# A change to a kernel

A Trainium2 kernel in raw Bass. Each change is traced through the code before it is run; then its result is given, and at the end why.

## The inputs

From the reference program:

~~~python
D_MODEL = 1024
BATCH = 1
SEQ = 256
DEPTH = 2
HEAD_DIM = 64
N_SB_HEADS = 8
N_MOBA_HEADS = 8
N_ATT_HEADS = N_SB_HEADS + N_MOBA_HEADS
ATT_W = N_ATT_HEADS * HEAD_DIM
SB_QBLOCK = 128
MOBA_BLOCK = 256
MOBA_TOPK = 3
MOBA_QBLOCK = 32
N_RET_HEADS = 4
RET_DK = D_MODEL // N_RET_HEADS
RET_DV = 2 * RET_DK
RET_QK_W = N_RET_HEADS * RET_DK
RET_V_W = N_RET_HEADS * RET_DV
RET_CHUNK = 128
D_FF = -(-8 * D_MODEL // 768) * 256
ROPE_THETA = 10000.0
NORM_EPS = 1e-6
GN_EPS = 1e-5
NEG = -1e30
N_EVEN = (DEPTH + 1) // 2
N_ODD = DEPTH // 2
CONV_WIDTH = 512
CONV_GROUPS = 8
CONV_K = 3
MLA_HEADS = 8
MLA_Q_LORA = 256
MLA_KV_LORA = 128
MLA_NOPE = 64
MLA_ROPE = 32
MLA_V = 64
MLA_QK = MLA_NOPE + MLA_ROPE
DIL_PATTERNS = ((128, 1), (512, 4), (2048, 16))
DIL_GROUPS = len(DIL_PATTERNS)
DIL_HEADS = 8
DIL_HEAD_DIM = 64
DIL_WIDTH = DIL_HEADS * DIL_HEAD_DIM
N_BRANCH = 3
Q_BLOCK = 128
EPS = 1e-6
SPLIT_POINTS = tuple(int(v) for v in np.cumsum(SPLIT_SIZES)[:-1])
def setup_inputs(seed=0):
    out = dict(first_inputs(seed))
    for name, value in second_inputs(seed + 1).items():
        if name != "x":
            out[name + "_2"] = value
    return out
def setup_inputs(seed=0):
    import zlib
    import numpy as np
    out = dict(_drawn_inputs(seed))
    spreads = {}
    factors = {'norm_g_2': 2.719,
     'b_gate_2': 2.784,
     'conv_b_2': 6.39,
     'q_a_norm_g_2': 8.0,
     'kv_a_norm_g_2': 8.0,
     'mla_q_norm_g_2': 8.0,
     'mla_k_norm_g_2': 8.0,
     'dil_q_norm_g_2': 8.0,
     'dil_k_norm_g_2': 8.0}
    for name, (base, spread) in spreads.items():
        noise = np.random.default_rng([zlib.crc32(name.encode()), seed]).standard_normal(out[name].shape)
        drawn = base * np.exp(spread * noise) if base else spread * noise
        out[name] = jnp.asarray(drawn.astype(out[name].dtype))
    for name, factor in factors.items():
        out[name] = (out[name] * factor).astype(out[name].dtype)
    return out
~~~

## The kernel

This version passes the check below. Parts that the changes do not touch are left out, as marked.

~~~python
from contextlib import ExitStack
import numpy as np
import concourse.bass as bass
from concourse import mybir
D = 1024
T = 256
P = 128
KT = D // P
HD = 64
D_FF = 2816
FT = D_FF // P
EPS = 1e-6
# ... lines 13 to 52 left out
N_COLS = C_HYB + LAYERS2 * LC
# ... lines 54 to 59 left out
SLOPES = [2.0 ** (-8.0 * (n + 1) / 24) for n in range(24)]
# ... lines 61 to 100 left out
        self.eng, self.sem, self.n = eng, sem, 0
# ... lines 102 to 105 left out
    def wait(self, n=None):
# ... lines 107 to 113 left out
def build(nc, a, out):
# ... lines 115 to 121 left out
    with ctx:
        def sb(name, shape, dt=fp32, stack=ctx):
            return stack.enter_context(nc.sbuf_tensor(name, shape, dt))
        def sem(name):
            return ctx.enter_context(nc.semaphore(name))
# ... lines 127 to 129 left out
        slopes = sb("slopes", [P, 24])
# ... lines 131 to 136 left out
        cols = sb("cols", [P, N_COLS])
# ... lines 138 to 141 left out
        ident = sb("ident", [P, P])
        ones = sb("ones", [P, P])
        mark = sb("mark", [P, HYB_S])
        cmask = sb("cmask", [P, 384])
        G = ctx.enter_context(nc.psum_tensor("G", [P, 2, 512], fp32))
        S = ctx.enter_context(nc.psum_tensor("S", [P, 3, 512], fp32))
        Tp = ctx.enter_context(nc.psum_tensor("Tp", [P, 2, 512], fp32))
        O = ctx.enter_context(nc.psum_tensor("O", [P, 512], fp32))
# ... lines 150 to 152 left out
        cs = sb("cs", [P, 1024], stack=first)
# ... lines 154 to 169 left out
        usum = sb("usum", [P, P], stack=att)
        sbm = sb("sbm", [P, 384], stack=att)
        mcos = sb("mcos", [P, T], stack=att)
        msin = sb("msin", [P, T], stack=att)
# ... lines 174 to 245 left out
        sq2 = ExitStack()
        sb("o2_gap", [P, 8], stack=sq2)
        for n, t in (("o2_dist", [P, 1024]), ("o2_bones", [P, P]), ("o2_lcs", [P, 2, 2, 16]),
                     ("o2_rows", [P, LAYERS2, 2, 96]), ("o2_dqk", [P, 24, T]), ("o2_dv", [P, 2, 1536])):
            sb(n, t, stack=sq2)
        qks = sb("qks", [P, 2, 2, 8 * 96], stack=sq2)
        sq2.close()
        w_raw = [sem(f"w_raw{i}") for i in range(4)]
        w_hi, w_lo = sem("w_hi"), sem("w_lo")
        blk_done = sem("blk_done")
        tok_done = sem("tok_done")
        slot_free = [sem(f"slot_free{i}") for i in range(4)]
        sq_ready = sem("sq_ready")
        sq_summed = sem("sq_summed")
        ss_done = sem("ss_done")
        ln_done = sem("ln_done")
        rstd_ready = sem("rstd_ready")
        t_ready = sem("t_ready")
        hi_ready = sem("hi_ready")
        h_ready = sem("h_ready")
        s_done, s_free = sem("s_done"), sem("s_free")
        t_done, t_free = sem("t_done"), sem("t_free")
        o_done, o_free = sem("o_done"), sem("o_free")
        o_hi = sem("o_hi")
        in_c, in_ones = sem("in_c"), sem("in_ones")
        in_x, in_cols, in_const, in_att = sem("in_x"), sem("in_cols"), sem("in_const"), sem("in_att")
        in_ret, in_hyb, in_small = sem("in_ret"), sem("in_hyb"), sem("in_small")
        ada_first = [sem(f"ada_first{i}") for i in range(8)]
        ada_raw = [sem(f"ada_raw{i}") for i in range(ADA_SLOTS)]
        ada_done = sem("ada_done")
        rows_done, rows_copied = sem("rows_done"), sem("rows_copied")
# ... lines 277 to 282 stand in the diff
        ah_hi, ah_ready = sem("ah_hi"), sem("ah_ready")
        r_sc, r_pt, r_o, r_of = sem("r_sc"), sem("r_pt"), sem("r_o"), sem("r_of")
        r_c, r_sq, r_norm, r_y, r_hi, r_lo = (sem(n) for n in ("r_c", "r_sq", "r_norm", "r_y", "r_hi", "r_lo"))
        c_ready, cn_ready = sem("c_ready"), sem("cn_ready")
        qk_in, qk_sq, qk_ss, qk_rs, qk_ready = (sem(n) for n in ("qk_in", "qk_sq", "qk_ss", "qk_rs", "qk_ready"))
        d_sq, d_rs, d_norm = sem("d_sq"), sem("d_rs"), sem("d_norm")
        mj_ready = sem("mj_ready")
        bias_ready = sem("bias_ready")
        weights_ready = sem("weights_ready")
        tanh_ready = sem("tanh_ready")
        a_ready = sem("a_ready")
        y_hi, y_lo = sem("y_hi"), sem("y_lo")
        half_done = sem("half_done")
        m_ready, m_hi, m_lo = sem("m_ready"), sem("m_hi"), sem("m_lo")
        lcol_ready = sem("lcol_ready")
        gain0_ready = sem("gain0_ready")
        u_hi, u_lo = sem("u_hi"), sem("u_lo")
        sqf_ready, sqf_summed = sem("sqf_ready"), sem("sqf_summed")
        ra_ready, mf_ready, mf_root = sem("ra_ready"), sem("mf_ready"), sem("mf_root")
        cs_scaled, csq_ready, z_ready = sem("cs_scaled"), sem("csq_ready"), sem("z_ready")
        dve_own, act_own, pool_own = sem("dve_own"), sem("act_own"), sem("pool_own")
        stored = sem("stored")
        def gslot(g):
            return G[:, g % 2, 0:T]
        def entry_gain(l, k):
            c = C_HYB + LC + L_NORM + k
            return cols[:, c:c + 1] if l else gain0[:, k:k + 1]
        def first_tile(b):
            return gslot(b) if b < 2 else S[:, b - 2, 0:T]
        def att_out(p):
            return O[:, 0:T] if p < 5 else S[:, p - 5, 0:T]
        def taken(g, r4=0):
            return g // 4 + 1 + r4
# ... lines 316 to 332 stand in the diff
                    sp_.dma_start(raw[:, s, :], a["w"][t * 4 + s]).then_inc(w_raw[s], 16)
            for m in range(1, KT, 2):
                for g in (G_END - KT + m - 1, G_END - KT + m):
                    sp_.wait_ge(slot_free[g % 4], taken(g))
                sp_.dma_start(out[:, m - 1:m + 1, :], x[:, m - 1:m + 1, :]).then_inc(stored, 16)
            sp_.wait_ge(stored, 16 * KT // 2)
        @block.gpsimd
        def _(pool):
            pool.wait_ge(ada_first[7], 16)
            for r in range(ADA_LATER):
                if r >= ADA_SLOTS:
                    pool.wait_ge(ada_done, r - ADA_SLOTS + 1)
                pool.dma_start(aw[:, r % ADA_SLOTS, :], a["ada"][16 + r]).then_inc(ada_raw[r % ADA_SLOTS], 16)
            pool.wait_ge(t_ready, 33)
            pool.dma_start(bones[:, :], a["bones"]).then_inc(in_hyb, 16)
            pool.dma_start(dist[:, :], a["dist"]).then_inc(in_hyb, 16)
            pool.dma_start(lcs[:, :, :, :], a["lcs"]).then_inc(in_hyb, 16)
            pool.dma_start(rows[:, :, :, :], a["rows"]).then_inc(in_hyb, 16)
            pool.wait_ge(in_hyb, 64)
            with pool.Fori(0, LAYERS2) as l:
                for j in range(24):
                    head, grp = j // 3, ORDER[j % 3]
                    k = j - 3
                    pool.wait_ge(s_free, L1_S + l * HYB_S + (score_uses(8 + k // 3) - 2 + k % 3 if j >= 3 else 0))
                    c = 8 * grp + head
                    w = DIST[grp].stop - DIST[grp].start
                    pool.tensor_tensor(bias[:, DIST[grp]], dist[:, DIST[grp]], slopes[:, c:c + 1].broadcast_to([P, w]),
                                       ALU.mult).then_inc(bias_ready, 1)
        @block.tensor
        def _(pe):
            def run(b, g, n_out, k_of, moving, b4=0, g4=0, each_k=None, half=None):
# ... lines 364 to 413 left out
            def run_tokens(b, g, j, b4=0, g4=0, by_parity=False):
                for jj, tt in {0: ((0, 0), (0, 1)), 1: ((1, 0), (1, 1)), 2: ((2, 0),), 3: ((3, 0), (2, 1), (3, 1))}[j]:
                    slot = (b + jj) % 4
                    o = G[:, (g + tt) % 2, :]
# ... lines 418 to 424 left out
                        if by_parity:
                            hh, hl = even_odd(h[:, k, 0:T])[:, tt, :], even_odd(h[:, k, T:2 * T])[:, tt, :]
                        else:
                            hh, hl = h[:, k, tt * P:(tt + 1) * P], h[:, k, T + tt * P:T + (tt + 1) * P]
                        wh, wl = whi[:, slot, kk * 512:(kk + 1) * 512], wlo[:, slot, kk * 512:(kk + 1) * 512]
                        pe.matmul(o, hh, wh, start=(k == 0), stop=False)
                        pe.matmul(o, hl, wh, start=False, stop=False)
                        ins = pe.matmul(o, hh, wl, start=False, stop=(k == KT - 1))
                    if tt == 1:
                        ins.then_inc(blk_done, 1)
                    elif jj == 3:
                        ins.then_inc(tok_done, 1)
            def run_two(b, g, base, b4=0, g4=0, src=None, ready=None):
                src = h if src is None else src
                hi_, lo_ = (hi_ready, h_ready) if ready is None else ready
                o = [gslot(g), gslot(g + 1)]
                for n in range(2):
                    pe.wait_ge(slot_free[(g + n - 2) % 4], taken(g + n - 2) + g4)
                pe.wait_ge(w_lo, b + 2 + 4 * b4)
                for k in range(KT):
                    pe.wait_ge(hi_, base + k + 1)
                    for n in range(2):
                        slot = (b + n) % 4
                        for w in (whi, wlo):
                            pe.matmul(o[n], w[:, slot, k * P:(k + 1) * P], src[:, k, 0:T], start=(k == 0 and w is whi),
                                      stop=False)
                for n in range(2):
                    for k in range(KT):
                        if n == 0:
                            pe.wait_ge(lo_, base + k + 1)
# ... lines 455 to 464 stand in the diff
                        pe.wait_ge(h_ready, k + 1)
                    if k == 0:
                        pe.wait_ge(w_lo, n + 1)
                    o = first_tile(n)
                    wh, wl = whi[:, n, k * P:(k + 1) * P], wlo[:, n, k * P:(k + 1) * P]
                    pe.matmul(o, wh, h[:, k, 0:T], start=(k == 0), stop=False)
                    pe.matmul(o, wh, h[:, k, T:2 * T], start=False, stop=False)
                    ins = pe.matmul(o, wl, h[:, k, 0:T], start=False, stop=(k == KT - 1))
                    if k == KT - 1:
                        ins.then_inc(blk_done, 1)
            def keep_busy(n, bank):
                for _ in range(n):
                    pe.matmul(bank[:, 0:P], ones[:, :], ones[:, :], start=True, stop=True)
            def sum_squares(base, k):
                pe.wait_ge(sq_ready, base + k + 1)
                ins = pe.matmul(S[:, 2, 0:T], ones[:, :], sq[:, k, :], start=(k == 0), stop=(k == KT - 1))
                if k == KT - 1:
                    ins.then_inc(ss_done, 1)
            def sum_of_squares(n):
                pe.wait_ge(sq_summed, n)
                pe.matmul(S[:, 2, 0:T], ones[:, :], sq[:, 0, :], start=True, stop=False)
                keep_busy(2, S[:, 0, :])
                pe.wait_ge(sq_ready, 8 * n + KT)
                pe.matmul(S[:, 2, 0:T], ones[:, :], sq[:, KT - 1, :], start=False, stop=True).then_inc(ss_done, 1)
                keep_busy(8, S[:, 0, :])
            def ada_rows(half, vec):
                if half:
                    pe.wait_ge(rows_copied, vec + 1)
                for kk in range(2):
                    q = 4 * half + 2 * vec + kk
                    pe.wait_ge(ada_first[q], 16)
                    for j in range(4):
                        ins = pe.matmul(Tp[32 * j:32 * j + 32, vec, :], silcb[:, 4 * kk + j, :],
                                        adaw[:, 2 * q + j // 2, 512 * (j % 2):512 * (j % 2) + 512],
                                        start=(kk == 0), stop=(kk == 1))
                ins.then_inc(rows_done, 1)
            def ada_cols(half, vec):
                pe.wait_ge(rows_copied, 2 * half + vec + 1)
                if half:
                    pe.wait_ge(vec_ready, vec + 1)
                elif vec:
                    pe.wait_ge(ln_done, 1)
                to = S[:, 2, :] if vec else O
                for m in range(4):
                    ins = pe.matmul(to[:, m:m + 1], adrow[:, vec, m * P:(m + 1) * P], ones[:, 0:1], start=True, stop=True)
                ins.then_inc(cols_done, 1)
            def of_h(m, k):
                return h[:, k, :]
            s_ring, t_ring, o_ring = Ring(3), Ring(2), Ring(1)
            def use_s():
                slot, freed, _ = s_ring.next()
                if not (isinstance(freed, int) and freed == 0):
                    pe.wait_ge(s_free, freed)
                return slot
            def use_t():
                slot, freed, _ = t_ring.next()
                if not (isinstance(freed, int) and freed == 0):
                    pe.wait_ge(t_free, freed)
                return slot
            def pv_head(odd, parts, ready, bank=None):
                to = O if bank is None else bank
                if not odd and bank is None:
                    _, freed, _ = o_ring.next()
                    if not (isinstance(freed, int) and freed == 0):
                        pe.wait_ge(o_free, freed)
                pe.wait_ge(*ready)
                o = 64 * odd
                for n, (v0, v1, p_) in enumerate(parts):
                    pe.matmul(to[o:o + 64, 0:T], v0, p_[:, 0:T], start=(n == 0), stop=False)
                    ins = pe.matmul(to[o:o + 64, P:T], v1, p_[:, T:384], start=False,
                                    stop=(n == len(parts) - 1))
                if odd:
                    ins.then_inc(o_done, 1)
            def transposes_p(src):
                slot = use_t()
                for j in range(3):
# ... lines 541 to 559 stand in the diff
                slot = use_s()
                t, o = hh // 2, 64 * (hh % 2)
                kk, qq = sqk[o:o + 64, 4 + t, :], sqk[o:o + 64, t, :]
                pe.matmul(S[:, slot, 0:T], kk[:, 0:P], qq, start=True, stop=True)
                pe.matmul(S[:, slot, T:384], kk[:, P:T], qq[:, P:T], start=True, stop=True).then_inc(s_done, 1)
            def sb_sums(hh):
                slot = use_s()
                pe.wait_ge(sb_sp, hh // 4 + 1)
                pe.matmul(S[:, slot, T:384], usum[:, :], sp[:, hh, T:384], start=True, stop=True)
                pe.matmul(S[:, slot, 0:T], usum[:, :], sp[:, hh, 0:T], start=True, stop=False)
                pe.matmul(S[:, slot, P:T], ones[:, :], sp[:, hh, T:384], start=False, stop=True).then_inc(s_done, 1)
            def sb_pair(p):
                if p == 0:
                    for g in range(20, 24):
                        pe.wait_ge(slot_free[g % 4], taken(g))
                else:
                    pe.wait_ge(s_free, L1_S)
                for hh in (2 * p, 2 * p + 1):
                    c = 64 * hh
                    pv_head(hh % 2, [(vtok[:, 0, c:c + 64], vtok[:, 1, c:c + 64], zs[:, hh, :])], (sb_a, hh + 1),
                            S[:, p - 1, :] if p else None)
            def moba_scores(i0):
                slots = [use_s(), use_s()]
                for c0, c1, q0, k1 in ((0, P, 0, P), (P, 384, P, T)):
                    for half in range(2):
                        for e in range(2):
                            g, o = (i0 + e) // 4, 32 * ((i0 + e) % 4)
                            q, kk = mro[o:o + 32, 2 * half + g, q0:q0 + P], mro[o:o + 32, 4 + 2 * half + g, 0:k1]
                            ins = pe.matmul(S[:, slots[e], c0:c1], q, kk, start=(half == 0), stop=(half == 1))
                            if c0 and half:
                                ins.then_inc(s_done, 1)
            for b in range(24):
# ... lines 592 to 613 left out
                if b == 14:
                    pe.wait_ge(in_att, 64)
# ... lines 616 to 657 left out
            def ret_sum(src, sem_, n):
                slot = use_t()
                pe.wait_ge(sem_, n)
                for m in range(4):
                    ins = pe.matmul(Tp[:, slot, 0:T], ones[:, :], sq[:, src + m, :], start=(m == 0), stop=(m == 3))
# ... lines 663 to 685 left out
            for l in range(LAYERS2):
# ... lines 687 to 699 left out
                def to_keys(src, at_cols):
                    slot = use_t()
                    for j, c in enumerate(at_cols):
                        ins = pe.transpose(Tp[:, slot, j * P:(j + 1) * P], src[:, c:c + P], ident[:, :])
# ... lines 704 to 708 left out
                def entry_sums():
                    pe.wait_ge(sq_summed, 4 + l)
                    pe.wait_ge(sq_ready, 8 * (5 + l))
                    pe.matmul(S[:, 2, 0:T], ones[:, :], sq[:, 0, :], start=True, stop=False)
                    ins = pe.matmul(S[:, 2, 0:T], ones[:, :], sq[:, KT - 1, :], start=False, stop=True)
                    if l == 0:
                        pe.wait_ge(sqf_summed, 1)
                        pe.wait_ge(sqf_ready, 8)
                        pe.matmul(S[:, 1, 0:T], ones[:, :], sqf[:, 0, :], start=True, stop=False)
                        ins = pe.matmul(S[:, 1, 0:T], ones[:, :], sqf[:, KT - 1, :], start=False, stop=True)
# ... lines 719 to 723 left out
                def lora_sums():
                    pe.wait_ge(csq_ready, l + 1)
                    for tiles in ((0, 1), (2,)):
                        slot = use_t()
                        for k in tiles:
                            ins = pe.matmul(Tp[:, slot, 0:T], ones[:, :], csq[:, k, :], start=(k == tiles[0]),
                                            stop=(k == tiles[-1]))
                        ins.then_inc(t_done, 1)
                def rotary_key():
                    slot = use_t()
                    for j in range(2):
                        ins = pe.matmul(Tp[:, slot, 32 * j:32 * j + 32], kpT[:, j * P:(j + 1) * P], ident[0:32, 0:32],
# ... lines 736 to 752 left out
                def mla_transposes(hh):
                    slot = use_t()
                    pe.wait_ge(qk_ready, l + 1)
                    for n in range(2):
                        for tt in range(2):
                            ins = pe.transpose(Tp[0:96, slot, (2 * n + tt) * P:(2 * n + tt + 1) * P],
                                               qk[:, n, tt, 96 * hh:96 * hh + 96], ident[:, :])
                    ins.then_inc(t_done, 1)
                def d_sums(j):
                    slot = use_t()
                    pe.wait_ge(d_sq, l * 24 + j + 1)
                    pe.matmul(Tp[:, slot, 0:T], bones[:, :], sq[:, j % 8, :], start=True, stop=True).then_inc(t_done, 1)
# ... lines 765 to 806 left out
                def pair_outs(p):
# ... lines 808 to 812 left out
                    for grp in range(1 if last < 8 else 3):
                        for kt in range(2):
                            for e in range(2):
                                i = 2 * p + e
                                to = O[64 * e:64 * e + 64, 0:T]
# ... lines 818 to 829 left out
                for i in range(17):
# ... lines 831 to 846 left out
                    if i >= 1:
                        pe.wait_ge(weights_ready, l * 16 + i)
                        for tiles in ((0, P, 2 * P),) if i <= 8 else WEIGHT_TILES if i == 16 else WEIGHT_TILES[:1]:
                            to_keys(sn[:, (i - 1) % 2, :], tiles)
# ... lines 851 to 864 left out
        def _(act):
            chain = Chain(act, act_own)
            def hi(n, r4=0):
                s = n % 4
                act.wait_ge(w_raw[s], 16 * (n // 4 + 1) + 16 * r4)
                if n >= 4:
                    act.wait_ge(blk_done, n - 3 + 4 * r4)
                act.activation(whi[:, s, :], raw[:, s, :], ACT.Copy).then_inc(w_hi, 1)
            def square_x(k):
                act.activation(sq[:, k, :], x[:, k, :], ACT.Square).then_inc(sq_ready, 1)
            def root(n):
                act.wait_ge(ss_done, n + 1)
                act.activation(rstd[:, :], S[:, 2, 0:T], ACT.Ln, bias=EPS, scale=1.0 / D).then_inc(ln_done, 1)
                act.wait_ge(ln_done, n + 1)
                act.activation(rstd[:, :], rstd[:, :], ACT.Exp, scale=-0.5).then_inc(rstd_ready, 1)
            def norm_hi(base_t, base_h, shift):
                for k in range(KT):
                    act.wait_ge(t_ready, base_t + k + 1)
                    if shift is None:
                        ins = act.activation(h[:, k, 0:T], sq[:, k, :], ACT.Copy)
                    else:
                        ins = act.activation(h[:, k, 0:T], sq[:, k, :], ACT.Identity, bias=mod[:, shift + k:shift + k + 1])
                    ins.then_inc(hi_ready, 1)
            t_ring = Ring(2)
            def evac_t(dst, n=384, scale=1.0):
                slot, _, done = t_ring.next()
                act.wait_ge(t_done, done)
                act.activation(dst, Tp[:, slot, 0:n], ACT.Copy, scale=scale).then_inc(t_free, 1)
            def evac_tokens(g, dst, tt):
                for half in range(2):
                    n = 2 * half + tt
                    act.activation(dst[:, tt, half * T:half * T + T], G[:, (g + n) % 2, half * T:half * T + T],
# ... lines 897 to 912 stand in the diff
            for half in range(2):
                for vec in range(2):
                    act.wait_ge(rows_done, 2 * half + vec + 1)
# ... lines 916 to 921 stand in the diff
                    act.activation(h[:, k, 0:T], sq[:, k, :], ACT.Identity, bias=mod[:, k:k + 1]).then_inc(hi_ready, 1)
                if half == 0:
                    for n in range(4):
                        hi(n)
            def softplus_part(g2):
                z4 = zs[:, 4 * g2:4 * g2 + 4, :]
                s4 = sp[:, 4 * g2:4 * g2 + 4, :]
                act.wait_ge(s_free, ATT_S.index(f"z{4 * g2 + 3}") + 1)
                chain.link(act.activation(s4, z4, ACT.Abs))
                chain.link(act.activation(s4, s4, ACT.Exp, scale=-1.0))
                act.activation(s4, s4, ACT.Ln, bias=1.0).then_inc(sb_ln, 1)
            def sb_weights(hh):
                act.wait_ge(s_free, ATT_S.index(f"c{hh}") + 1)
                act.activation(zs[:, hh, :], zs[:, hh, :], ACT.Exp).then_inc(sb_a, 1)
            def o_split(p):
                act.wait_ge(o_done, p + 1)
                act.activation(oh[:, (p + 4) % 8, 0:T], att_out(p), ACT.Copy).then_inc(o_hi, 1)
            def moba_exps(i):
                act.wait_ge(s_free, ATT_S.index(f"m{i}") + 1)
                for qt, r in ((0, slice(0, P)), (1, slice(P, 384))):
                    ins = act.activation(pr[:, i % 2, r], pr[:, i % 2, r], ACT.Exp, scale=-1.0,
                                         bias=mn[:, i % 2, qt:qt + 1], accum_out=rs[:, i % 2, qt:qt + 1])
                ins.then_inc(p_ready, 1)
            def qkv_tile(b):
                tokens = vtok[:, :, 512:1024] if b < 12 else vtok[:, :, 0:512]
                if b in (10, 22):
                    act.wait_ge(tok_done, b // 12 + 1)
                    evac_tokens(G_QKV + b - 2, tokens, 0)
                act.wait_ge(blk_done, b + 1)
                if b // 4 in (2, 5):
# ... lines 952 to 955 left out
                if b < 8:
                    dst, scale = mqk[:, b, :], -HD ** -0.5 if b < 4 else 1.0
                else:
                    dst, scale = sqk[:, (b - 12) // 2 + 4 * (b % 2), :], 1.0 if b % 2 else HD ** -0.5
                act.activation(dst, first_tile(b) if b < 4 else gslot(b), ACT.Copy, scale=scale)\
# ... lines 961 to 998 left out
            def ffn(b, g):
                with act.Fori(0, FT // 2) as i:
                    for q in range(2):
                        gg = g + 2 * q
                        act.wait_ge(blk_done, b + 2 * q + 1 + 4 * i)
                        act.activation(sg[:, q, :], gslot(gg), ACT.Silu).then_inc(slot_free[gg % 4], 1)
# ... lines 1005 to 1007 left out
                        act.activation(ah[:, i * 2 + q, 0:T], af[:, q, :], ACT.Copy).then_inc(ah_hi, 1)
# ... lines 1009 to 1019 left out
            def ret_part(hh, part):
                if part == 1:
# ... lines 1022 to 1026 left out
                    act.activation(sq[:, 0:4, :], S[:, 1:3, :].rearrange("p b (m t) -> p (b m) t", m=2),
                                   ACT.Copy).then_inc(r_of, 1)
# ... lines 1029 to 1032 left out
                elif part == 3:
# ... lines 1034 to 1036 left out
                    act.activation(rstd[:, :], Tp[:, slot, 0:T], ACT.Ln, bias=GN_EPS, scale=1.0 / 512).then_inc(t_free, 1)
# ... lines 1038 to 1040 left out
                    act.activation(yr[:, 4 * hh:4 * hh + 4, 0:T], sq[:, 0:4, :], ACT.Copy).then_inc(r_hi, 1)
            for b in range(48):
# ... lines 1043 to 1047 left out
                if b < 16:
                    act.activation(rqk[:, b, :], gslot(g), ACT.Copy, scale=1.0 if b < 8 else 256 ** -0.5)\
# ... lines 1050 to 1053 left out
                else:
                    act.activation(rg[:, b - 32, :], gslot(g), ACT.Silu).then_inc(slot_free[g % 4], 1)
# ... lines 1056 to 1064 left out
            def entry_tile(l, m, g, r4):
# ... lines 1066 to 1070 left out
                if l == 0:
                    act.activation(sqf[:, m, :], x[:, m, :], ACT.Square, scale=cols[:, C_FINAL + m:C_FINAL + m + 1])\
# ... lines 1073 to 1082 left out
            for l in range(LAYERS2):
# ... lines 1084 to 1097 left out
                def raw_out(j):
                    done(j)
                    dst = cF[:, j, :] if j < 3 else kpT if j == 3 else bz[:, j - 4, :]
                    src = gslot(G_HYB + j)
                    freed(act.activation(dst, src[0:32, :] if j == 3 else src, ACT.Copy), j)
                def norm_tiles(ks):
                    for k in ks:
                        act.wait_ge(t_ready, 32 + l * 8 + k + 1)
                        act.activation(h[:, k, 0:T], sq[:, k, :], ACT.Copy).then_inc(hi_ready, 1)
# ... lines 1107 to 1137 left out
                def lora_roots():
                    for n, width in ((0, 256), (1, 128)):
                        slot = wait_t()
                        act.activation(cr[:, n, :], Tp[:, slot, 0:T], ACT.Ln, bias=EPS, scale=1.0 / width).then_inc(t_free, 1)
                        act.wait_ge(t_free, L1_T + l * HYB_T + t_ring.n)
                        act.activation(cr[:, n, :], cr[:, n, :], ACT.Exp, scale=-0.5).then_inc(c_ready, 1)
                def rotary_key():
                    slot = wait_t()
                    act.activation(kpe[:, :, :], Tp[:, slot, 0:64].rearrange("p (j c) -> p j c", j=2),
                                   ACT.Copy).then_inc(t_free, 1)
                def d_root(j):
# ... lines 1149 to 1151 left out
                    act.activation(at[:, j % 2, :], Tp[:, slot, 0:T], ACT.Ln, bias=EPS, scale=1.0 / HD).then_inc(t_free, 1)
                    act.wait_ge(t_free, L1_T + l * HYB_T + t_ring.n)
                    act.activation(at[:, j % 2, :], at[:, j % 2, :], ACT.Exp, scale=-0.5).then_inc(d_rs, 1)
                for j in range(24):
# ... lines 1156 to 1158 left out
                    freed(act.activation(dqk[:, j, :].rearrange("p (two i) -> p two i", two=2), dq, ACT.Copy), H_DQ + j)
# ... lines 1160 to 1173 left out
                    if j >= 16:
                        slot = wait_t()
                        act.activation(qkT[:, j - 16, :], Tp[0:96, slot, :], ACT.Copy).then_inc(t_free, 1)
# ... lines 1177 to 1202 left out
                def y_split(idx, ready, src):
                    act.wait_ge(*ready)
                    act.activation(yh[:, idx, 0:T], src, ACT.Copy).then_inc(y_hi, 1)
                def head_block(j):
# ... lines 1207 to 1210 left out
                    elif kind == 0:
                        freed(act.activation(at[:, 0, :], gslot(G_HYB + j), ACT.Copy), j)
# ... lines 1213 to 1215 left out
                for i in range(18):
# ... lines 1217 to 1228 left out
                    if 1 <= i <= 16:
                        for c0, c1 in ((0, 384),) if i <= 8 else ((0, 512), (512, 1024)):
                            slot = wait_t()
                            act.activation(pt2[:, (i - 1) % 2, c0:c1], Tp[:, slot, 0:c1 - c0], ACT.Copy).then_inc(t_free, 1)
                for mm in range(4):
                    for q in range(9):
# ... lines 1235 to 1243 left out
                        if q in (6, 8):
                            m = 2 * mm + q // 8
                            act.wait_ge(m_ready, l * 8 + m + 1)
                            act.activation(mh[:, m, 0:T], mg[:, m % 2, :], ACT.Copy, scale=0.5).then_inc(m_hi, 1)
# ... lines 1248 to 1257 left out
        def _(dve):
# ... lines 1259 to 1263 left out
            def bc(ap, n, axis=1):
                return ap.unsqueeze(axis).broadcast_to([P, n, ap.shape[-1]])
            def ada_dot(w, n):
                return dve.tensor_tensor_reduce(out=w, in0=w, in1=cs[:, :], scale=1.0,
                                                scalar=cols[:, C_ADAB + n:C_ADAB + n + 1], op0=ALU.mult, op1=ALU.add,
# ... lines 1269 to 1272 left out
            def mod_gain(v, gain):
                dve.wait_ge(ada_done, 8 * v + 8 - 16)
                chain.link(dve.scalar_tensor_tensor(out=modA[:, :], in0=mod[:, 8 * v:8 * v + 8], scalar=1.0,
                                                    in1=cols[:, gain:gain + 8], op0=ALU.add, op1=ALU.mult))
# ... lines 1277 to 1298 left out
            dve.wait_ge(in_cols, 16)
            dve.wait_ge(silu_c, 1)
            for half in range(2):
                k0 = 4 * half
                dve.wait_ge(cols_done, 2 * half + 1)
                dve.tensor_tensor(mod[:, 8 + k0:12 + k0], O[:, 0:4], cols[:, C_ADAB + 8 + k0:C_ADAB + 12 + k0], ALU.add)\
                   .then_inc(vec_ready, 1)
                dve.wait_ge(vec_ready, 2 * half + 1)
                dve.scalar_tensor_tensor(out=modA[:, k0:k0 + 4], in0=mod[:, 8 + k0:12 + k0], scalar=1.0,
                                         in1=cols[:, C_G0 + k0:C_G0 + k0 + 4], op0=ALU.add, op1=ALU.mult)\
# ... lines 1309 to 1315 left out
                dve.tensor_tensor(mod[:, k0:k0 + 4], S[:, 2, 0:4], cols[:, C_ADAB + k0:C_ADAB + k0 + 4], ALU.add)\
# ... lines 1317 to 1325 left out
            def rope_moba(n):
                A, B = mqk[:, 4 * n:4 * n + 4:2, :], mqk[:, 4 * n + 1:4 * n + 4:2, :]
                RA, RB = mro[:, 4 * n:4 * n + 2, :], mro[:, 4 * n + 2:4 * n + 4, :]
                cos, sin = bc(mcos[:, :], 2), bc(msin[:, :], 2)
# ... lines 1330 to 1332 left out
                    dve.wait_ge(rope_ready, 1)
                dve.tensor_tensor(RA, A, cos, ALU.mult)
                chain.link(dve.tensor_tensor(rtmp[:, :, :], B, sin, ALU.mult))
                chain.link(dve.tensor_tensor(RA, RA, rtmp[:, :, :], ALU.subtract))
                dve.tensor_tensor(RB, B, cos, ALU.mult)
                chain.link(dve.tensor_tensor(rtmp[:, :, :], A, sin, ALU.mult))
                dve.tensor_tensor(RB, RB, rtmp[:, :, :], ALU.add).then_inc(rope_ready, 1)
            def softplus(g2):
                z4, s4 = zs[:, 4 * g2:4 * g2 + 4, :], sp[:, 4 * g2:4 * g2 + 4, :]
                dve.wait_ge(sb_ln, g2 + 1)
                dve.scalar_tensor_tensor(out=s4, in0=z4, scalar=0.0, in1=s4, op0=ALU.max, op1=ALU.add).then_inc(sb_sp, 1)
            def minus_sums(hh):
                slot = wait_s()
                dve.tensor_tensor(zs[:, hh, :], zs[:, hh, :], S[:, slot, 0:384], ALU.subtract).then_inc(s_free, 1)
            def o_split(p):
                dve.wait_ge(o_hi, p + 1)
                o = (p + 4) % 8
                dve.tensor_tensor(oh[:, o, T:2 * T], att_out(p), oh[:, o, 0:T], ALU.subtract).then_inc(o_free, 1)
            def moba_minima(i):
                slot = wait_s()
                if i >= 2:
                    dve.wait_ge(t_done, 0 + i - 1)
                for qt, r in ((0, slice(0, P)), (1, slice(P, 384))):
                    ins = dve.tensor_tensor_reduce(out=pr[:, i % 2, r], in0=S[:, slot, r], in1=cmask[:, r], scale=1.0,
                                                   scalar=3e38, op0=ALU.add, op1=ALU.min,
                                                   accum_out=mn[:, i % 2, qt:qt + 1])
                ins.then_inc(s_free, 1)
            def moba_normalise(i):
                s = i % 2
                dve.wait_ge(p_ready, i + 1)
# ... lines 1363 to 1371 stand in the diff
                if 12 <= b < 20:
                    moba_minima(b - 12)
                if b in (15, 17, 19, 21):
                    o_split((b - 15) // 2)
                if b >= 1:
                    lo(b + 3)
                if 12 <= b < 20:
                    moba_normalise(b - 12)
                if b in (15, 17, 19, 21):
                    for hh in (b - 15, b - 14):
                        slot = wait_s()
                        dve.tensor_tensor(zs[:, hh, :], S[:, slot, 0:384], sbm[:, :], ALU.add).then_inc(s_free, 1)
                if b in (5, 9):
                    rope_moba(b // 4 - 1)
                if b in (19, 23):
                    softplus(b // 4 - 4)
                if b >= 1:
                    ada_later(b - 1)
            for p in range(4, 8):
                o_split(p)
            norms = [0]
            def x_update(b, n_blocks, g, ends, gate, scale=None, last=False, later=()):
                norms[0] += 1
                dve.wait_ge(ada_done, 8 * gate + 8 - 16)
                def add_squares(m):
                    dve.wait_ge(sq_ready, 8 * norms[0] + m + 1)
                    if m > 1:
                        chain.wait()
                    ins = dve.tensor_tensor(sq[:, 0, :], sq[:, 0, :], sq[:, m, :], ALU.add)
                    if m < KT - 2:
# ... lines 1402 to 1455 left out
            def ret_part(hh, part):
# ... lines 1457 to 1463 left out
                elif part == 3:
                    dve.wait_ge(r_norm, hh + 1)
                    for m in range(4):
                        c = C_RETGN + 4 * hh + m
                        ins = dve.scalar_tensor_tensor(out=sq[:, m, :], in0=sq[:, m, :], scalar=cols[:, c:c + 1],
# ... lines 1469 to 1516 left out
            dve.tensor_tensor(gain0, cols[:, C_FINAL:C_FINAL + 8], cols[:, c:c + 8], ALU.mult).then_inc(gain0_ready, 1)
# ... lines 1518 to 1530 left out
            for l in range(LAYERS2):
# ... lines 1532 to 1544 left out
                dve.tensor_copy(lcol[:, :], cols[:, C_HYB:].rearrange("p (l c) -> p l c", l=LAYERS2)[:, l, :])\
# ... lines 1546 to 1577 left out
                for k in range(4):
                    n = G_HYB + k
                    dve.wait_ge(slot_free[n % 4], taken(n) + g4)
                    dst = cF[:, k, :] if k < 3 else kpT
                    ins = dve.tensor_tensor(dst, dst, rstd[0:32, :] if k == 3 else rstd[:, :], ALU.mult)
# ... lines 1583 to 1601 left out
                def x_normed(k):
                    dve.scalar_tensor_tensor(out=x[:, k, :], in0=x[:, k, :], scalar=cols[:, C_FINAL + k:C_FINAL + k + 1],
# ... lines 1604 to 1627 left out
                def mla_scale():
                    dve.wait_ge(qk_rs, l + 1)
                    chain.link(dve.tensor_scalar(s32[:, 0:16], s32[:, 0:16], -96.0 ** -0.5, None, ALU.mult))
                    chain.link(dve.tensor_tensor(qk_rows, qk_rows, s32[:, :].unsqueeze(2).broadcast_to([P, 32, 96]),
                                                 ALU.mult))
                def mla_gain():
                    for n in range(2):
                        v = qk[:, n, :, :].rearrange("p t (h c) -> p (t h) c", c=96)
                        ins = dve.tensor_tensor(v, v, rows[:, l, n, :].unsqueeze(1).broadcast_to([P, 16, 96]), ALU.mult)
                    chain.link(ins)
                def mla_rope(n):
# ... lines 1639 to 1642 left out
                    cos = lcs[:, 0, :, :].unsqueeze(2).broadcast_to([P, 2, 8, 16])
                    sin = lcs[:, 1, :, :].unsqueeze(2).broadcast_to([P, 2, 8, 16])
# ... lines 1645 to 1687 left out
                def minima(i):
                    s = i % 2
                    for grp in ORDER if i >= 8 else (0,):
# ... lines 1691 to 1695 left out
                        else:
                            add = cmask[:, :]
# ... lines 1698 to 1749 left out
                def pair_gate(p):
                    z = bz[:, p, :] if p < 4 else cz[:, p - 4, :]
                    dve.wait_ge(o_done, L1_O + l * 8 + p + 1)
                    to, o = (hpair[:, :], O[:, 0:T]) if p < 4 else \
                        (even_odd(hpair[:, :]), O[:, 0:T].rearrange("p (two i) -> p two i", two=2))
# ... lines 1755 to 1813 left out
def tables():
# ... lines 1815 to 1819 left out
    t = {"ident": np.eye(P, dtype=f), "ones": np.ones((P, P), f)}
    t["cmask"] = np.where(dist >= 0, 0, MASKED).astype(f)
    t["usum"] = (r[:, None] >= r[None, :]).astype(f)
    q2 = np.concatenate([np.arange(T), np.arange(P, T)])
    k2 = np.concatenate([np.zeros(T, int), np.full(P, P)])
    t["sbm"] = np.where(k2[None, :] + r[:, None] < q2[None, :], 0, -MASKED).astype(f)
# ... lines 1826 to 1830 left out
    t["slopes"] = np.tile(np.array(SLOPES, f)[None, :], (P, 1))
    t["bones"] = np.kron(np.eye(2), np.ones((64, 64))).astype(f)
# ... lines 1833 to 1836 left out
    t["mcos"], t["msin"] = (np.tile(g(m).T, (4, 1)).astype(f) for g in (np.cos, np.sin))
# ... lines 1838 to 1846 left out
def blocks(w, cols=None, tiles=None):
    if cols is not None:
        w = w[:, cols]
    k, n = w.shape
    v = w.reshape(k // P, P, n // P, P).transpose(2, 0, 1, 3)
    return v if tiles else v.reshape(-1, 8, P, P)
def token_blocks(w, cols=None):
    if cols is not None:
        w = w[:, cols]
# ... lines 1856 to 1859 left out
def lay_out(i):
# ... lines 1861 to 1876 left out
    for l in range(LAYERS2):
# ... lines 1878 to 1884 left out
        g = blocks(gate, tiles=True).reshape(3, 8, 8, P, P)
        o = np.stack([blocks(i[f"w_out_{b}_2"][l], tiles=True) for b in "abc"])
# ... lines 1887 to 1897 left out
    cols = [columns(i["norm_gains"]), columns(i["final_norm"]), columns(i["ret_gn"]), columns(i["ada_b"])]
    for l in range(LAYERS2):
        cols += [columns(i["norm_g_2"][l]), columns(i["b_gate_2"][l]), columns(i["conv_w_2"][l]),
# ... lines 1901 to 1904 left out
    return {
        "w": w, "ada": ada, "cols": np.concatenate(cols, axis=1), "c": columns(i["c"]), "crow": i["c"].reshape(1, D),
        "x": i["x"][0].T.reshape(KT, P, T).transpose(1, 0, 2),
        "rows": np.broadcast_to(rows[None], (P, LAYERS2, 2, 96)),
# ... lines 1909 to 1924 left out
~~~

## The check

Each version is built for the chip and then run in the instruction-level simulator with its race detector on. The run must end, and the outputs must be finite and agree with the reference within bounds. A version can fail by a data race, a semaphore race, a deadlock, NaN or inf, wrong values, a read of memory that it has not written, or a refusal by the build. The simulator fills memory that was never written with NaN and refuses most reads of bytes that still belong to an earlier tile.

## Change 1, to the kernel above

~~~diff
--- before.py
+++ after.py
@@ -277,6 +277,7 @@
         cols_done, vec_ready, gain_done = sem("cols_done"), sem("vec_ready"), sem("gain_done")
         silu_col = sem("silu_col")
         silu_c = sem("silu_c")
+        cs_wide, cs_copied = sem("cs_wide"), sem("cs_copied")
         rope_ready = sem("rope_ready")
         sb_ln, sb_sp, sb_a = sem("sb_ln"), sem("sb_sp"), sem("sb_a")
         p_ready, pn_ready = sem("p_ready"), sem("pn_ready")
@@ -316,17 +317,21 @@
         block = ctx.enter_context(nc.Block())
         @block.sync
         def _(sp_):
-            sp_.dma_start(cs[:, :], a["crow"].broadcast_to([P, 1024])).then_inc(in_c, 16)
             sp_.dma_start(silc[:, 0:8], a["c"]).then_inc(in_c, 16)
-            sp_.dma_start(cols[:, :], a["cols"]).then_inc(in_cols, 16)
+            sp_.dma_start(cs[0:1, :], a["crow"]).then_inc(in_c, 16)
             sp_.dma_start(ones[:, :], a["ones"]).then_inc(in_ones, 16)
             sp_.dma_start(x[:, :, :], a["x"]).then_inc(in_x, 16)
+            sp_.dma_start(cols[:, :], a["cols"]).then_inc(in_cols, 16)
             for q in range(8):
                 if q == 4:
                     for n in range(4):
                         sp_.dma_start(raw[:, n, :], a["w"][n]).then_inc(w_raw[n], 16)
                 sp_.dma_start(adaw[:, 2 * q:2 * q + 2, :], a["ada"][2 * q:2 * q + 2].rearrange("r p c -> p r c"))\
                    .then_inc(ada_first[q], 16)
+            for dst, name in ((usum, "usum"), (sbm, "sbm"), (mcos, "mcos"), (msin, "msin")):
+                sp_.dma_start(dst[:, :], a[name]).then_inc(in_att, 16)
+            for dst, name in ((ident, "ident"), (cmask, "cmask"), (slopes, "slopes")):
+                sp_.dma_start(dst[:, :], a[name]).then_inc(in_const, 16)
             with sp_.Fori(1, N_BLOCKS // 4) as t:
                 for s in range(4):
                     sp_.wait_ge(w_lo, t * 4 - 3 + s)
@@ -455,10 +460,7 @@
                         ins = pe.matmul(o[n], whi[:, (b + n) % 4, k * P:(k + 1) * P], src[:, k, T:2 * T], start=False,
                                         stop=(k == KT - 1))
                     ins.then_inc(blk_done, 1)
-            def run_first(half):
-                tiles = [(k, n) for k in (range(0, 4) if half == 0 else range(4, 6)) for n in range(4)]
-                if half:
-                    tiles += [(k, n) for n in range(4) for k in range(6, 8)]
+            def run_first(tiles):
                 for k, n in tiles:
                     if n == 0:
                         pe.wait_ge(hi_ready, k + 1)
@@ -541,19 +543,32 @@
                     ins = pe.transpose(Tp[:, slot, j * P:(j + 1) * P], src[:, j * P:(j + 1) * P], ident[:, :])
                 ins.then_inc(t_done, 1)
             pe.wait_ge(in_ones, 16)
-            keep_busy(20, S[:, 0, :])
+            keep_busy(16, S[:, 0, :])
             for k in range(KT):
                 sum_squares(0, k)
             pe.wait_ge(silu_c, 1)
-            for half in range(2):
-                for vec in range(2):
-                    idle = S[:, 0, :] if half == 0 else Tp[:, 0, :] if vec else O
-                    keep_busy(4, idle)
-                    ada_rows(half, vec)
-                    keep_busy(3, idle)
-                    ada_cols(half, vec)
-                keep_busy(6 if half else 22, idle)
-                run_first(half)
+            keep_busy(2, S[:, 0, :])
+            ada_rows(0, 0)
+            for n in range(2):
+                ins = pe.matmul(G[:, n, :], ones[0:1, :], cs[0:1, 512 * n:512 * n + 512], start=True, stop=True)
+            ins.then_inc(cs_wide, 1)
+            ada_cols(0, 0)
+            keep_busy(6, S[:, 0, :])
+            ada_rows(0, 1)
+            keep_busy(3, S[:, 0, :])
+            ada_cols(0, 1)
+            keep_busy(30, S[:, 0, :])
+            pe.wait_ge(cs_copied, 1)
+            run_first([(0, n) for n in range(4)])
+            ada_rows(1, 0)
+            run_first([(1, n) for n in range(4)])
+            ada_cols(1, 0)
+            run_first([(2, n) for n in range(4)])
+            ada_rows(1, 1)
+            run_first([(3, n) for n in range(4)])
+            ada_cols(1, 1)
+            keep_busy(8, O)
+            run_first([(k, n) for k in range(4, 6) for n in range(4)] + [(k, n) for n in range(4) for k in range(6, 8)])
             def sb_scores(hh):
                 g = 13 + 2 * (hh // 2)
                 pe.wait_ge(slot_free[g % 4], taken(g))
@@ -897,16 +912,12 @@
                                    ACT.Copy).then_inc(slot_free[(g + n) % 4], 1)
             act.wait_ge(in_c, 32)
             act.activation(silc[:, 8:16], silc[:, 0:8], ACT.Silu).then_inc(silu_col, 1)
-            act.activation(cs[:, :], cs[:, :], ACT.Silu)
+            act.activation(cs[0:1, :], cs[0:1, :], ACT.Silu)
             act.wait_ge(silu_col, 1)
             act.activation(silcb[:, :, :], silc[:, 8:16].unsqueeze(2).broadcast_to([P, 8, 32]), ACT.Copy,
                            scale=1.0 / 32).then_inc(silu_c, 1)
             act.preload_act_table_set(LNEXP)
             act.wait_ge(in_x, 16)
-            for dst, name in ((ident, "ident"), (cmask, "cmask"), (slopes, "slopes")):
-                act.dma_start(dst[:, :], a[name]).then_inc(in_const, 16)
-            for dst, name in ((usum, "usum"), (sbm, "sbm"), (mcos, "mcos"), (msin, "msin")):
-                act.dma_start(dst[:, :], a[name]).then_inc(in_att, 16)
             for k in range(KT):
                 square_x(k)
             root(0)
@@ -916,6 +927,10 @@
                     if half:
                         act.wait_ge(cols_done, vec + 1)
                     act.activation(adrow[:, vec, :], Tp[:, vec, :], ACT.Copy).then_inc(rows_copied, 1)
+                    if half == 0 and vec == 0:
+                        act.wait_ge(cs_wide, 1)
+                        act.activation(cs[:, 0:512], G[:, 0, :], ACT.Copy)
+                        act.activation(cs[:, 512:1024], G[:, 1, :], ACT.Copy).then_inc(cs_copied, 1)
                 act.wait_ge(vec_ready, 2 * half + 2)
                 for k in range(4 * half, 4 * half + 4):
                     act.wait_ge(t_ready, k + 1)
@@ -1363,9 +1378,12 @@
                 chain.link(dve.reciprocal(ri[:, s, :], rs[:, s, :]))
                 dve.tensor_scalar(pr[:, s, 0:P], pr[:, s, 0:P], ri[:, s, 0:1], None, ALU.mult)
                 dve.tensor_scalar(pr[:, s, P:384], pr[:, s, P:384], ri[:, s, 1:2], None, ALU.mult).then_inc(pn_ready, 1)
-            dve.wait_ge(in_att, 64)
-            dve.wait_ge(in_const, 48)
+            dve.wait_ge(cs_copied, 1)
             for b in range(25):
+                if b == 5:
+                    dve.wait_ge(in_att, 64)
+                if b == 12:
+                    dve.wait_ge(in_const, 48)
                 if b in (22, 24):
                     for hh in range(2 * b - 44, 2 * b - 40):
                         minus_sums(hh)
~~~

### Trace

1. The hunks, in order.
 - Two new semaphores, `cs_wide` and `cs_copied`.
 - Sync queue: only row 0 of `cs` is loaded, `cols` moves behind `x`, and the `in_att` and `in_const` loads arrive here from the ACT queue.
 - `run_first` takes a tile list.
 - PE prologue: the half/vec loop is unrolled. Two matmuls into G banks 0 and 1 broadcast `cs` row 0. The tiles for k = 0..3 are interleaved with `ada_rows(1, .)` and `ada_cols(1, .)`, and filler matmuls go to S bank 0 and, at the end, to O.
 - ACT: Silu on `cs[0:1, :]` only; seven DMAs removed; two copies from G into `cs`.
 - DVE: waits on `cs_copied` before the loop, on `in_att` at b == 5 and on `in_const` at b == 12.

2. Loads of `c`. `silc[:, 0:8]` and `cs[0:1, :]` each add 16 to `in_c`, and ACT does `act.wait_ge(in_c, 32)`, the full sum, so both have landed. `crow` is laid out as `reshape(1, D)`, so source and destination are both [1, 1024]. This closes.

3. Who writes `cs` rows 1..127 before DVE reads them? ACT's `act.activation(cs[:, 0:512], G[:, 0, :], ACT.Copy)` and its twin cover all 1024 columns of 128 partitions. The second copy increments `cs_copied`, and DVE waits for 1 before the b loop that calls `ada_later`. The Trainium skill gives the ScalarE queue as strict FIFO, so the increment on the second copy covers the first.

4. Is `cs` row 0 after Silu when PE reads it? PE waits `silu_c` 1, raised by the `silcb` activation that follows the Silu on the same FIFO. The matmul uses `ones[0:1, :]` (K = 1, M = 128) and a moving operand of 512 columns, giving 512 fp32 per output, one bank. `in_ones` was waited on. ACT overwrites row 0 only after `cs_wide` 1, on the second matmul; matmuls complete in order. Both operands and the result are legal.

5. G banks 0 and 1 are then `first_tile(0)` and `first_tile(1)`. PE does `pe.wait_ge(cs_copied, 1)` before `run_first([(0, n) ...])`, so the copies out of G are finished. The `start` at k == 0 resets each bank. This closes.

6. Can the new order hang? PE: `ada_rows(0, 0)` gives `rows_done` 1, then `cs_wide` 1, then `ada_cols(0, 0)` waits `rows_copied` 1. ACT: `rows_done` 1, copy, `rows_copied` 1, then waits `cs_wide` 1, already issued by PE without needing ACT. `cols_done` 1 follows, then vec 1 in the same way. `run_first` at k = 0 needs `hi_ready` 1, `h_ready` 1 and `w_lo`, all from half 0, as before. No cycle appears.

7. Interleaved accumulation: the open groups after k = 0 sit in G0, G1, S0 and S1. `ada_rows(1, .)` writes Tp, `ada_cols(1, 0)` writes O and `ada_cols(1, 1)` writes S bank 2. None clears an open group's bits. The 30 fillers into S bank 0 precede k = 0. This closes.

8. The final filler: `keep_busy(8, O)` writes `O[:, 0:128]` with `start=True`. `ada_cols(1, 0)` left its result in `O[:, 0:4]`, raising `cols_done` from 2 to 3. DVE at half = 1 waits `cols_done` 3 and reads `O[:, 0:4]` into `mod[:, 12:16]`, raising `vec_ready` to 3. Does PE wait for that read before the filler?
 - `run_first` for k = 2 and 3: `hi_ready` 3, 4 and `h_ready` 3, 4.
 - `ada_rows(1, 1)`: `rows_copied` 2 and `ada_first`.
 - `ada_cols(1, 1)`: `rows_copied` 4, and `vec_ready` `vec + 1` = 2.
 `vec_ready` 2 is reached in half 0 (ACT's half 0 wait is for 2), so it does not include the half 1 read.

9. Could `rows_copied` 4 carry the order through ACT? For half 1, vec 0 ACT waits `rows_done` 3 and `cols_done` 1, and copies; for vec 1 it waits `rows_done` 4 and `cols_done` 2, and copies. Its wait on `vec_ready` 4 comes after both copies. Of the counts that DVE raises, ACT had seen before half 1 only `vec_ready` 2 and `t_ready` 4. None follows DVE's second read of O.

10. Could `h_ready` 4 carry it, since some DVE lines in the half loop are left out? In the passing version `run_first(0)` needed k = 0..3, hence `h_ready` 4, before `ada_rows(1, 0)` and `ada_cols(1, 0)` could run. DVE's half 1 read of O needs `cols_done` 3 from that `ada_cols`. With DVE one in-order queue, `h_ready` 4 must come before that read, or the earlier version would hang. The DVE half loop is untouched, so `h_ready` 4 says nothing about the read. `hi_ready` 4 likewise belongs to ACT's half 0.

11. The earlier version used `Tp[:, 0, :]` as the idle bank for half 1, vec 1. Its copy out by ACT was covered by `rows_copied` 3 in `ada_cols(1, 0)`, and O was not written again there. The new filler therefore makes an unordered PE write against a DVE read in the same bank and quadrants. The Trainium skill states that TensorE writing and VectorE reading one bank and quadrant at once is a PSUM collision with no arbitration. In likely timing DVE reads long before, during the k = 2 and 3 matmuls, so values may be right, yet nothing orders the two.

12. Moved constants: `mcos` and `msin` are first read by `rope_moba` at b == 5, after that trip's `in_att` wait at the loop top. `cmask` is first read at b == 12 by `moba_minima`, after `in_const`. PE waits `in_att` 64 at b == 14 itself. `sbm` is read at b = 15. `slopes` is read by Pool after `t_ready` 33, a late count. These close, as does `cols`, by `in_cols`.

13. The broadcast path, the waits moved in DVE and the reordering hold. The fault is the pair in steps 8 to 10: `keep_busy(8, O)` against DVE's half 1 read of `O[:, 0:4]`. It exists on every schedule as a missing order, so the race detector is expected to report it before any numeric comparison.

Verdict before the run: it fails with a data race (chance of passing: 9 in 100).

### Result

The version failed with a data race.

~~~text
PsumBankConflict: PSUM bank conflict (core 0): PE WRITE(O) and the earlier DVE READ(O) both use PSUM bank 7, partitions 0-31, and nothing orders them: the earlier instruction is DVE instruction #16 and engine PE is only synchronized with DVE instructions through #15.
Prior Instruction I-13963 : DVE TensorTensor wait:S[cols_done]>=3 out=[dt.float32@mod_set+12:[[96, 128], [1, 4]]] in=[dt.float32@O_set:[[512, 128], [1, 4]], dt.float32@cols_set+68:[[266, 128], [1, 4]]] op=AluOpType.add  update:S[vec_ready]++1
Current Instruction I-604 :  PE Matmult out=[dt.float32@O_set:[[512, 128], [1, 128]]] in=[dt.float32@ones_set:[[128, 128], [1, 128]], dt.float32@ones_set:[[128, 128], [1, 128]]] start_tensor_calc=True stop_tensor_calc=True tile_size=(128, 128) tile_position=(0, 0) 
~~~

## Trying a fix

Steps 8 to 10 found this: `keep_busy(8, O)` is the PE write in bank 7, and DVE instruction #16, waiting `cols_done` 3, is the read; PE is synchronized only through #15. The filler needs a bank whose last reader PE has awaited: `Tp[:, 0, :]`, by step 11's `rows_copied` 3.

~~~diff
--- before.py
+++ after.py
@@ -568,5 +568,5 @@
             run_first([(3, n) for n in range(4)])
             ada_cols(1, 1)
-            keep_busy(8, O)
+            keep_busy(8, Tp[:, 0, :])
             run_first([(k, n) for k in range(4, 6) for n in range(4)] + [(k, n) for n in range(4) for k in range(6, 8)])
             def sb_scores(hh):
~~~

ACT's last read of Tp bank 0 raises `rows_copied` to 3, and `ada_cols(1, 0)` and `ada_cols(1, 1)` wait for 3 and 4 before the filler. The passing version put its fillers there at this point too. No semaphore count, buffer or accumulation group changes, since the open groups lie in G and S banks 0 and 1. What remains is a second fault hidden by the first, perhaps in the `cs` broadcast or the moved loads; the trace closes both. Chance of passing: 87 in 100.

The patched version passed the check.

The run confirms the patch: the check passes with the filler in `Tp[:, 0, :]`, though the patched version was not run on a chip. It cures the fault, adds no wait, and gives up no overlap and no part of the change; no other printed place needs mending. The forecast's "ACT's last read of Tp bank 0" holds for the prologue, since `evac_t` reads that ring later. The `cs` broadcast and the moved loads passed only together with the other hunks.

## Why change 1 failed

The deciding rule is the PSUM page's: two engines may not access one bank and quadrant at once, so a wait must order them. An earlier count on the same semaphore does not cover a later read.

Before the change, PE's prologue fillers in O came before `ada_cols(1, 0)`. `run_first(0)` had already waited for `hi_ready` 1, which ACT raises after `vec_ready` 2, past DVE's half 0 read of O. The later fillers went to `Tp[:, 0, :]`.

A chip can be harmed: an overlap raises an error and gives bad data, and a filler ahead of the read replaces the four columns.

The trace in hindsight. The verdict was right, and steps 8 to 10 decided it by testing `vec_ready`, `rows_copied` and `h_ready` in turn. Step 10 rested on left-out DVE lines, through an argument from the earlier version not hanging; the message's count of DVE instructions agrees with it. Step 6 also leaned on unseen half-loop lines. The patched version, which differs only in the filler's bank, bears out its no-cycle claim and the closures of steps 2 to 5, 7 and 12 in the simulator, with all hunks together. Step 11's "In likely timing DVE reads long before" is a guess that no run tested.

To carry over. When filler matmuls are moved or given another PSUM bank, find the last access by another engine to the same bank and quadrants. Check that a wait already passed by PE orders that particular access before the filler, directly or through another engine, and does not stop at an earlier one on the same semaphore.
